# A change to a kernel

A Trainium2 kernel in raw Bass. Each change is traced through the code before it is run; then its result is given, and at the end why.

## The inputs

From the reference program:

~~~python
D_MODEL = 2048
BATCH = 1
SEQ = 256
DEPTH = 1
SSM_WIDTH = D_MODEL // 2
SSM_GROUP = 16
SSM_GROUPS = SSM_WIDTH // SSM_GROUP
SSM_STATE = 64
ATTN_WIDTH = D_MODEL - SSM_WIDTH
HEAD_DIM = 128
N_HEADS = ATTN_WIDTH // HEAD_DIM
DILATED_BRANCHES = ((128, 1), (512, 4), (2048, 16))
FFN_HIDDEN = ((8 * D_MODEL + 3 * 256 - 1) // (3 * 256)) * 256
IN_PROJ_WIDTH = SSM_WIDTH + 3 * ATTN_WIDTH
N_MOD = 6
DT_MIN = 1e-3
DT_MAX = 1e-1
NORM_EPS = 1e-6
MASK_VALUE = -1e30
CHUNK = 64
N_META = 16
D_MIX = D_MODEL
D_POOL = D_MIX // 2
POOL_WINDOWS = (2, 4, 8, 16)
N_POOL_GROUPS = len(POOL_WINDOWS)
POOL_GROUP = D_POOL // N_POOL_GROUPS
D_ATT = D_MIX - D_POOL
N_HEADS_2 = D_ATT // HEAD_DIM
D_IN = D_POOL + 3 * D_ATT + N_HEADS_2
D_FF = ((8 * D_MODEL // 3 + 255) // 256) * 256
Q_BLOCK = 128
EPS = 1e-6
_drawn_inputs = setup_inputs
def setup_inputs(seed=0):
    out = dict(first_inputs(seed))
    for name, value in second_inputs(seed + 1).items():
        if name != "x":
            out[name + "_2"] = value
    return out
def setup_inputs(seed=0):
    import zlib
    import numpy as np
    out = dict(_drawn_inputs(seed))
    spreads = {}
    factors = {'norm1_w': 8.0,
     'ssm_a_re': 64.0,
     'ssm_a_im': 64.0,
     'ssm_log_dt': 64.0,
     'ssm_b_re': 64.0,
     'ssm_b_im': 64.0,
     'ssm_c_re': 64.0,
     'ssm_c_im': 64.0,
     'q_norm_w': 8.0,
     'k_norm_w': 8.0,
     'norm2_w': 8.0,
     'ffn1_norm_2': 11.368,
     'q_norm_2': 128.667,
     'k_norm_2': 101.287,
     'ffn2_norm_2': 10.932,
     'mix_norm_2': 4.001,
     'b_forget_2': 33.024,
     'pool_scale_2': 8.0}
    for name, (base, spread) in spreads.items():
        noise = np.random.default_rng([zlib.crc32(name.encode()), seed]).standard_normal(out[name].shape)
        drawn = base * np.exp(spread * noise) if base else spread * noise
        out[name] = __import__('jax').numpy.asarray(drawn.astype(out[name].dtype))
    for name, factor in factors.items():
        out[name] = (out[name] * factor).astype(out[name].dtype)
    return out
~~~

## The kernel

This version passes the check below. Parts that the changes do not touch are left out, as marked.

~~~python
from contextlib import ExitStack
import numpy as np
import concourse.bass as bass
from concourse import mybir
F32 = mybir.dt.float32
F32R = mybir.dt.float32r
ALU = mybir.AluOpType
ACT = mybir.ActivationFunctionType
AX_X = mybir.AxisListType.X
P = 128
D = 2048
KT = D // P
QUADS = KT // 4
SEQ = 256
META = 16
T = META + SEQ
# ... lines 17 to 19 left out
GROUP = 512
CK = 4
RING = 4
PARTS = (4, 4, 3)
STATES = 64
SSM_TILES = 64 * STATES // P
STEP = 4
# ... lines 27 to 35 left out
SEQ_COLS = slice(META, T)
SHIFT_COLS = slice(META - 2, META)
UP1_COLS = slice(META - 2, T)
V_C, V_N1, V_N2, V_F1, V_MIX, V_F2, V_D, V_PS, V_QK = 0, 16, 32, 48, 64, 80, 96, 104, 112
V_ROWS = 116
SHIFT1, SCALE1, GATE1, SHIFT2, SCALE2, GATE2 = 0, 16, 32, 48, 64, 80
C_IDENT, C_ONES, C_ONEHOT, C_END = 0, 128, 256, 256 + HEADS * HEADS
def constants():
    ident = np.eye(P, dtype=np.float32)
# ... lines 45 to 50 left out
    dist, mult, mask = [], [], []
# ... lines 52 to 69 left out
        self.name, self.iters, self.groups, self.cpg, self.order = name, iters, groups, cpg, order
# ... lines 71 to 73 left out
        self.before = {k: tally[k] for k in "SV"}
# ... lines 75 to 85 left out
def plan():
    tally = {"n": 0, "g": 0, "S": 0, "V": 0}
    ph = []
    def add(name, iters, groups, cpg, order=None):
        ph.append(Phase(tally, name, iters, groups, cpg, order or "S" * (groups * cpg)))
    def ffn(name):
        for i, groups in enumerate(PARTS):
            add(f"{name}.up{i}", groups, 2, 4, "SSSSVSVSSVSV" if name == "ffn1" and i == 0 else None)
            if groups == 4:
# ... lines 95 to 102 stand in the diff
    ffn("ffn2")
    add("w_in_2", 4, 2, 4)
# ... lines 105 to 107 left out
def build(nc, a, out):
    phases = plan()
    byname = {p.name: p for p in phases}
    order = {p.name: i for i, p in enumerate(phases)}
    stack = ExitStack()
    with stack:
# ... lines 114 to 117 left out
        def at(name, shape, dt=F32, offset=None):
            n = 4 * int(np.prod(shape[1:]))
            if offset is None:
                offset = cursor[0]
                cursor[0] += (n + 63) // 64 * 64
                assert cursor[0] <= base + slab_bytes, (name, cursor[0] - base, slab_bytes)
            return nc.alloc_sbuf_tensor_at(name, shape, dt, offset=offset)
        raw = [at(f"raw{i}", [P, CK, GROUP]) for i in range(RING)]
        w_at = cursor[0]
        w_hi = [at(f"w_hi{i}", [P, CK, GROUP], F32R) for i in range(2)]
        w_lo = [at(f"w_lo{i}", [P, CK, GROUP], F32R) for i in range(2)]
        res = at("res", [P, KT, T])
        act_at = cursor[0]
        act_hi = at("act_hi", [P, KT, T], F32R)
        act_lo = at("act_lo", [P, KT, T], F32R)
# ... lines 133 to 135 left out
        two_at = cursor[0]
        sig = at("sig", [P, 4, T])
        val = at("val", [P, 4, T])
        proj_at = cursor[0]
        proj = at("proj", [P, 32, T])
        ssq_at = cursor[0]
        ssq = at("ssq", [P, QUADS, T])
        rstd = at("rstd", [P, T])
        rtmp = at("rtmp", [P, T])
        const = at("const", [P, C_END])
        vecs = at("vecs", [P, V_ROWS])
        mod = at("mod", [P, 96])
        bada = at("bada", [P, 96])
        gain = at("gain", [P, KT])
# ... lines 150 to 154 left out
        ident = const[:, C_IDENT:C_IDENT + P]
# ... lines 156 to 158 left out
        xin = at("xin", [P, 2, D], offset=hid_at)
        metain = at("metain", [META, D], offset=hid_at + 16384)
# ... lines 161 to 172 stand in the diff
            area[which][0] += n
            assert area[which][0] <= area[which][1], name
            return at(name, shape, dt, offset=o)
        bb = over("x", "bb", [P, 2, SSM_TILES, 16])
        ctr = over("x", "ctr", [P, 2, SSM_TILES, 16])
# ... lines 178 to 201 left out
        b_nat = over("t", "b_nat", [P, 2, SSM_TILES, 16])
# ... lines 203 to 210 stand in the diff
        sel_r = at("sel_r", [HEADS, HEADS, P], F32R, offset=area["m"][0] - 4 * HEADS * P)
# ... lines 212 to 231 left out
        mult = at("mult", [P, 384], offset=ssq_at)
# ... lines 233 to 244 left out
        ps = stack.enter_context(nc.psum_tensor("ps", [P, 8, 512], F32))
        def sem(name):
            return stack.enter_context(nc.semaphore(name))
        raw_landed = [sem(f"raw_landed{i}") for i in range(RING)]
        hi_ready, lo_ready = sem("hi_ready"), sem("lo_ready")
        chunk_done = sem("chunk_done")
        bank_free = [sem("bank_free_a"), sem("bank_free_b")]
        sig_ready, glu_mul, hid_step, hid_ready = sem("sig_ready"), sem("glu_mul"), sem("hid_step"), sem("hid_ready")
        gate_mul, next_hi_ready = sem("gate_mul"), sem("next_hi_ready")
        act_ready = sem("act_ready")
        sq_ready, ssq_ready, ssq_sum = sem("sq_ready"), sem("ssq_ready"), sem("ssq_sum")
        ms_ready, root_ready, norm_val, norm_bias = sem("ms_ready"), sem("root_ready"), sem("norm_val"), sem("norm_bias")
        dve_link, act_link, pool_link = sem("dve_link"), sem("act_link"), sem("pool_link")
        const_in, vec_in, x_in, mix_in = sem("const_in"), sem("vec_in"), sem("x_in"), sem("mix_in")
        x_t, vec_t, vec_copied, cond_ready, mod_ready = sem("x_t"), sem("vec_t"), sem("vec_copied"), sem("cond_ready"), sem("mod_ready")
# ... lines 260 to 265 stand in the diff
        fr_step, fr_ready, tab_step, tab_ready, dec_ready, dd_ready = (sem(n) for n in (
            "fr_step", "fr_ready", "tab_step", "tab_ready", "dec_ready", "dd_ready"))
        rot_step, g_ready, h_ready, y_ready = (sem(n) for n in ("rot_step", "g_ready", "h_ready", "y_ready"))
        hs_sq, hs_mm, hs_ms, hs_root, hs_rstd, hs_bc, hs_done = (sem(n) for n in (
# ... lines 270 to 274 left out
        pre_act, pre_pool, par_ready, inverse = sem("pre_act"), sem("pre_pool"), sem("par_ready"), sem("inverse")
        gelu_done, y_split, pool_zero = sem("gelu_done"), sem("y_split"), sem("pool_zero")
# ... lines 277 to 284 left out
        def rows(w, r0, r1):
            return w[r0:r1, :].rearrange("(t p) n -> p t n", p=P)
        ada_rows = rows(a["w_ada"][0], 0, D)
        def w_ada(c, col):
            return ada_rows[:, CK * c:CK * c + CK, bass.ds(col, GROUP)]
        def scale2_chunk(v):
            return w_ada(v % 4, SCALE2 * P + v // 4 * GROUP)
        def first_chunk(j):
# ... lines 293 to 299 stand in the diff
                    w[:, CK * (j % 2):CK * (j % 2) + CK, (j // 2) * GROUP:(j // 2) * GROUP + GROUP]
            if name == "w_out":
                w = rows(a[name][0], 0, D)
                return lambda it, j, v=None: scale2_chunk(4 + v) if v is not None else \
# ... lines 304 to 310 stand in the diff
            part = int(what[-1])
            h0 = GROUP * sum(PARTS[:part])
# ... lines 313 to 353 left out
        def landed(eng, p, it, j):
            eng.wait_ge(raw_landed[j % RING], 16 * (p.n0 // RING + j // RING + 1) + it * (16 * p.body // RING))
        def split_hi(act, p, it, j):
            b = p.order[:j].count("S") % 2
            landed(act, p, it, j)
            n = p.nth(it, j)
            if not (isinstance(n, int) and n < 2):
                act.wait_ge(chunk_done, n - 1)
            act.activation(w_hi[b][:, :, :], raw[j % RING][:, :, :], ACT.Copy).then_inc(hi_ready, 1)
        def split_lo(dve, p, it, j):
            b = p.order[:j].count("S") % 2
            dve.wait_ge(hi_ready, p.nth(it, j) + 1)
            dve.tensor_tensor(w_lo[b][:, :, :], raw[j % RING][:, :, :], w_hi[b][:, :, :].bitcast(F32),
                              ALU.subtract).then_inc(lo_ready, 1)
        def condition(dve, p, it, j, acc, c):
            landed(dve, p, it, j)
            v = p.nth(it, j)
            for t in range(CK):
# ... lines 372 to 376 left out
                else:
                    dve.scalar_tensor_tensor(out=acc, in0=w, scalar=x, in1=acc, op0=ALU.mult, op1=ALU.add).then_inc(acc_step, 1)
        def gather(pe, acc, bank_, col):
            for m in range(4):
                mm = pe.matmul(ps[:, bank_, col + m:col + m + 1], acc[:, P * m:P * m + P], ones[:, 0:1], start=True, stop=True,
                               skip_group_check=True)
# ... lines 383 to 389 stand in the diff
                    stage(evac, late)(p, it, g - 1)
# ... lines 391 to 395 left out
            def body(it, first=False):
                sj = 0
                for j in range(p.body):
                    if first and ahead and p.order[j] == "S" and sj in ahead:
                        ahead[sj]()
                    if p.order[j] == "V":
                        if acc is not None:
# ... lines 403 to 412 stand in the diff
                    split(eng, p, it, j)
# ... lines 414 to 435 left out
        def group_index(p, it, g):
            return 1 + p.g0 // 2 + g // 2 + it * (p.groups // 2)
        def bank(half, cols):
            return ps[:, 4 * half:4 * half + 4, 0:cols.stop - cols.start]
        def counted(sem_, base_):
            return lambda c: (sem_, base_ + c + 1)
        def out_tile(name, half, m, n):
            if name == "w_in":
                return ps[:, 2 * half + m // 2, n * (m % 2):n * (m % 2) + n]
            return ps[:, 4 * half + m, 0:n]
        def products(pe, name, hi, lo, cols, ready, norm=None, beside=None, within=None):
# ... lines 447 to 480 left out
        def token_products(pe, name, hi, lo, ready, after=None):
# ... lines 482 to 507 left out
        def link(eng, which, ins):
            s = {"dve": dve_link, "act": act_link, "pool": pool_link}[which]
            linked[which] += 1
            ins.then_inc(s, 1)
            eng.wait_ge(s, linked[which])
        NORMS = ["norm1", "norm2", "ffn1_2", "mix_2", "ffn2_2"]
        def norm_pe(pe, name, bank_=0):
            i = NORMS.index(name)
            for g in range(QUADS):
                pe.wait_ge(ssq_ready, QUADS * i + g + 1)
                mm = pe.matmul(ps[:, bank_, 0:T], ones, ssq[:, g, :], start=(g == 0), stop=(g == QUADS - 1))
            mm.then_inc(ssq_sum, 1)
# ... lines 520 to 530 stand in the diff
            dve.tensor_scalar(rtmp[:, :], ps[:, bank_, 0:T], 1.0 / D, EPS, ALU.mult, ALU.add).then_inc(ms_ready, 1)
        def root_dve(dve, name):
# ... lines 533 to 556 stand in the diff
            ACT0[nm] = total
# ... lines 558 to 566 left out
        def weight(name, k):
# ... lines 568 to 580 left out
        def next_lo(dve, name, q):
            dve.wait_ge(next_hi_ready, QUADS * list(LATER).index(name) + q + 1)
            for t in range(4):
                k = 4 * q + t
                c = normed_cols(name)
                ins = dve.scalar_tensor_tensor(out=into(name)[1][:, k, c], in0=res[:, k, c], scalar=weight(name, k),
# ... lines 587 to 602 left out
        def scaled_out(dve, p, it, g):
            group_done(dve, p, it, g)
            cols = slice(0, T)
            dst = proj[:, 4 * g:4 * g + 4, cols] if isinstance(it, int) and it == 0 else \
                proj[:, bass.ds(it * (4 * p.groups) + 4 * g, 4), cols]
# ... lines 608 to 630 stand in the diff
            return sum(PARTS) * FFNS.index(f) + sum(PARTS[:int(what[-1])])
# ... lines 632 to 653 left out
        def gate_dve(dve, p, it, g):
# ... lines 655 to 663 left out
            if g == 1:
# ... lines 665 to 671 left out
                if shifted(p):
                    for m in range(4):
                        ins = dve.scalar_tensor_tensor(out=val[:, m, 0:n], in0=val[:, m, 0:n], scalar=up_bias[:, 1, m:m + 1],
                                                       in1=sig[:, m, 0:n], op0=ALU.add, op1=ALU.mult)
                else:
                    ins = dve.tensor_tensor(val[:, :, 0:n], sig[:, :, 0:n], val[:, :, 0:n], ALU.mult)
# ... lines 678 to 743 left out
        def bind(eng, f):
            if isinstance(f, tuple):
                return tuple(bind(eng, e) for e in f)
            return lambda p, it, g: f(eng, p, it, g)
# ... lines 748 to 759 left out
        def ffn_pe(pe, f, ready0, norm=None):
# ... lines 761 to 773 left out
        def ffn_act(act, f, pending, last, norm=None):
            for i in range(len(PARTS)):
# ... lines 776 to 778 left out
                pending = run_phase(act, f"{f}.down{i}", split_hi, bind(act, e), pending,
                                    ahead={4: lambda: rows_act(act, 0), 5: lambda: rows_act(act, 1)} if f == "ffn3" and i == 0 else None)
# ... lines 781 to 783 left out
        def ffn_dve(dve, f, pending, evac, last, norm=None):
            for i in range(len(PARTS)):
                up = run_phase(dve, f"{f}.up{i}", split_lo, bind(dve, gate_dve), pending, accg2 if f == "ffn1" and i == 0 else None,
                               ahead=mean_root(dve, norm) if i == 0 else None)
                def settle(up=up, p=byname[f"{f}.down{i}"]):
                    up()
                    if p.g0:
                        for h in range(2):
                            dve.wait_ge(bank_free[h], p.g0 // 2)
                pending = run_phase(dve, f"{f}.down{i}", split_lo, bind(dve, last if i == len(PARTS) - 1 else evac), settle,
                                    ahead={3: lambda: gate2_dve(dve)} if f == "ffn1" and i == 0 else None)
# ... lines 795 to 801 stand in the diff
            return slice(64 * h, 64 * h + 64)
# ... lines 803 to 806 left out
        def e_view(b, h, r):
# ... lines 808 to 816 stand in the diff
            ins.then_inc(pre_pool, 1)
            pool.wait_ge(pre_pool, pre_steps[0])
        def q_(i):
            return pre[:, i, :]
# ... lines 821 to 881 left out
        def params_turned(act):
            act.wait_ge(par_t, 1)
            act.activation(par[:, P_ZRE:P_ZRE + 3, :], ps[:, 4, T + 64:T + 160].rearrange("p (s t) -> p s t", s=3), ACT.Copy)
            act.activation(row(P_AIM), ps[:, 4, T + 160:T + 192], ACT.Copy)
            act.activation(row(P_PHI), ps[:, 4, T:T + 32], ACT.Copy, scale=float(STEP))
            act.activation(row(P_DEC), ps[:, 4, T + 32:T + 64], ACT.Copy).then_inc(par_ready, 1)
# ... lines 888 to 919 left out
        PRE_STEPS = 32 + 6 + 6 + 1 + 2
        def gate1_acc(dve):
            def acc(quad, c):
                if c == 0 and quad >= 2:
                    dve.wait_ge(mod_sum, 8 + quad - 1)
                return accg1[:, quad % 2, :]
            return acc
        def ssm_pool(pool):
# ... lines 928 to 940 left out
            for i in range(BLOCKS):
# ... lines 942 to 949 left out
                for h in range(2):
                    ins = pool.tensor_tensor(e_view(b, h, 0)[:, :, 0:3, h, :], m0[half_rows(h)], m1[half_rows(h)], ALU.subtract)
# ... lines 952 to 956 left out
                for h in range(2):
                    ins = pool.tensor_tensor(e_view(b, h, 1)[:, :, 0:3, h, :], m0[half_rows(h)], m1[half_rows(h)], ALU.add)
# ... lines 959 to 969 left out
        def e_slots(act, i):
            b = i % 2
            if i >= 2:
                act.wait_ge(k_ps, i - 1)
            for h in range(2):
                for r in range(2):
                    ins = act.activation(e_view(b, h, r)[:, :, 3, h, :], bb[half_rows(h), r, four(i), :], ACT.Copy)
            ins.then_inc(e_slot, 1)
# ... lines 978 to 987 left out
        def tables(act, i):
# ... lines 989 to 996 left out
            act.activation(cs[:, :, :], ab[:, :, :], ACT.Sin, scale=-TWO_PI, bias=half_pi[:, :]).then_inc(tab_ready, 1)
# ... lines 998 to 1008 stand in the diff
                    act.wait_ge(s_ready, i)
                act.activation(bt[:, :, :, :].rearrange("p r t n -> p r (t n)"), ps[:, 5:7, :], ACT.Copy).then_inc(bt_ready, 1)
# ... lines 1011 to 1036 left out
        def states_in(dve, i):
            dve.wait_ge(s_ready, i + 1)
            dve.wait_ge(tab_ready, i + 1)
            dve.wait_ge(dec_ready, i + 1)
            if i:
                dve.wait_ge(h_ready, i)
            bu = ps[:, 4, :].rearrange("p (r n) -> p r n", r=2)
            dve.tensor_tensor(flat(t1), bu, both(cs), ALU.mult)
            dve.tensor_tensor(flat(t2), bu[:, ::-1, :], both(sn), ALU.mult).then_inc(rot_step, 1)
            dve.wait_ge(rot_step, 4 * i + 1)
            dve.tensor_tensor(t1[:, 0, :, :], t1[:, 0, :, :], t2[:, 0, :, :], ALU.add)
            dve.tensor_tensor(t1[:, 1, :, :], t1[:, 1, :, :], t2[:, 1, :, :], ALU.subtract).then_inc(rot_step, 1)
            dve.wait_ge(rot_step, 4 * i + 2)
            for r in range(2):
                ins = dve.tensor_tensor_scan(flat(gg)[:, r, :], dec[:, :, :].rearrange("p t n -> p (t n)"), flat(t1)[:, r, :],
                                             0.0, ALU.mult, ALU.add)
            ins.then_inc(rot_step, 1)
        def states_out(dve, i):
            dve.wait_ge(rot_step, 4 * i + 3)
            dve.tensor_tensor(flat(t1), flat(gg), both(cs), ALU.mult)
            dve.tensor_tensor(flat(t2), flat(gg)[:, ::-1, :], both(sn), ALU.mult).then_inc(rot_step, 1)
            dve.wait_ge(rot_step, 4 * i + 4)
            if i:
                dve.wait_ge(y_mm, i)
            dve.tensor_tensor(hh[:, 0, :, :], t1[:, 0, :, :], t2[:, 0, :, :], ALU.subtract)
            dve.tensor_tensor(hh[:, 1, :, :], t1[:, 1, :, :], t2[:, 1, :, :], ALU.add).then_inc(h_ready, 1)
        def c_powers(dve, i):
# ... lines 1064 to 1077 left out
            for h in range(2):
                dve.tensor_tensor(c_view(h, 0)[:, :, 1:5, h, :], m0[half_rows(h)], m1[half_rows(h)], ALU.add)
# ... lines 1080 to 1092 stand in the diff
            if m in GATE1_AT:
                g = GATE1_AT.index(m)
                pe.wait_ge(acc_step, CK * (byname["w_in"].before["V"] + 4 * g + 4))
                gather(pe, accg1[:, g % 2, :], 7, SEQ + 4 * g)
# ... lines 1097 to 1103 stand in the diff
                b = i % 2
                small_sums(pe, m, i)
# ... lines 1106 to 1111 left out
                        mm = pe.transpose(ps[:, 5 + r, P * t:P * t + P], eb[:, b, r, t, :], ident)
                mm.then_inc(bt_ps, 1)
# ... lines 1114 to 1120 stand in the diff
                        for r in range(2):
                            mm = pe.matmul(ps[:, 4, SEQ * r + STEPS * t:SEQ * r + STEPS * t + STEPS], bt[:, r, t, :], proj[:, i, step_cols(t)],
# ... lines 1123 to 1133 left out
            if slot == 2:
                if i >= 2:
                    pe.wait_ge(y_ready, i - 1)
                if i:
                    pe.wait_ge(t_ready, i)
                    pe.wait_ge(h_ready, i)
                    for t in range(4):
                        o = STEPS * t
                        pe.matmul(ps[:, 7, o:o + STEPS], tt[:, t, :], proj[:, i - 1, step_cols(t)], start=True, stop=False)
# ... lines 1143 to 1153 stand in the diff
            if m == 31:
# ... lines 1155 to 1161 stand in the diff
        def heads_pe(pe, m):
            n = HEADS_AT.index(m)
            pe.wait_ge(hs_sq, n + 1)
            for e in range(4):
                for s_ in range(2):
                    c = SEQ + 32 + 16 * (n // 2) + 8 * s_ + 4 * (n % 2) + e
                    mm = pe.matmul(ps[:, 7, c:c + 1], proj[:, 24 + e, META + P * s_:META + P * s_ + P], ones[:, 0:1],
# ... lines 1169 to 1175 stand in the diff
                dve.wait_ge(hs_root, 1)
                link(dve, "dve", dve.reciprocal(hs[:, 2, :], hs[:, 2, :]))
                link(dve, "dve", dve.tensor_tensor(hs[:, 3, :], hs[:, 2, :], hs[:, 2, :], ALU.mult))
# ... lines 1179 to 1185 stand in the diff
            def _(sp):
                sp.dma_start(vin[V_C:V_C + 16, :], a["c"].rearrange("a (t p) -> (a t) p", p=P)).then_inc(vec_in, 16)
                for row, nm in ((V_N1, "norm1_w"), (V_N2, "norm2_w"), (V_F1, "ffn1_norm_2"), (V_MIX, "mix_norm_2"), (V_F2, "ffn2_norm_2")):
                    sp.dma_start(vin[row:row + 16, :], a[nm].rearrange("a (t p) -> (a t) p", p=P)).then_inc(vec_in, 16)
# ... lines 1190 to 1199 left out
            def _(act):
# ... lines 1201 to 1224 left out
                def squares(qs):
                    for q in qs:
# ... lines 1227 to 1229 left out
                        act.activation(v[:, :, :], res[:, 4 * q:4 * q + 4, :], ACT.Square).then_inc(sq_ready, 1)
                squares((0, 1))
                act.wait_ge(mix_in, 16 * 4)
                act.activation(ldt[:, 2:4], ldt[:, 0:2], ACT.Exp).then_inc(pre_act, 1)
# ... lines 1234 to 1255 stand in the diff
            @block.gpsimd
            def _(pool):
# ... lines 1258 to 1287 stand in the diff
                dve.wait_ge(mod_sum, 16)
                dve.tensor_tensor(mod[:, GATE1:GATE1 + 32], ps[:, 7, SEQ:SEQ + 32], bada[:, GATE1:GATE1 + 32], ALU.add)
            @block.tensor
            def _(pe):
# ... lines 1292 to 1303 left out
                    mm.then_inc(x_t, 1)
# ... lines 1305 to 1347 stand in the diff
        UNITS = [(h, qt) for h in range(HEADS) for qt in range(2)]
# ... lines 1349 to 2154 left out
~~~

## The check

Each version is built for the chip and then run in the instruction-level simulator with its race detector on. The run must end, and the outputs must be finite and agree with the reference within bounds. A version can fail by a data race, a semaphore race, a deadlock, NaN or inf, wrong values, a read of memory that it has not written, or a refusal by the build. The simulator fills memory that was never written with NaN and refuses most reads of bytes that still belong to an earlier tile.

## Change 1, to the kernel above

~~~diff
--- before.py
+++ after.py
@@ -95,8 +95,8 @@
                 add(f"{name}.down{i}", 2, 2, 4)
             else:
                 add(f"{name}.down{i}", 1, 4, groups)
-    add("ada1", 8, 0, 4, "VVVV")
-    add("w_in", 4, 2, 4, "SV" * 8)
+    add("ada1", 1, 2, 4, "VVVVVVVVSS" * 4)
+    add("w_in", 1, 6, 4, "SVSVSVV" * 8)
     add("glu", 1, 2, 2, "SV" * 4)
     add("w_out", 1, 4, 4, "SVVSVSVSVSVVSV" + "SV" * 4 + "S" * 6)
     ffn("ffn1")
@@ -161,12 +161,12 @@
         vin = at("vin", [V_ROWS, P], offset=hid_at + 24576)
         badain = at("badain", [96, P], offset=hid_at + 24576 + 512)
         rows_ = at("rows_", [P, 2, D], offset=proj_at)
-        acc1 = at("acc1", [P, 8, GROUP], offset=proj_at)
         accg1 = at("accg1", [P, 2, GROUP], offset=proj_at + 28 * 4 * T)
         accg2 = at("accg2", [P, 4, GROUP], offset=proj_at)
         accb2 = at("accb2", [P, 4, GROUP], offset=act_at)
         area = {"h": [hid_at, hid_at + 25600], "x": [hid_at + 25600, two_at], "q": [ssq_at, ssq_at + 6 * 4 * T],
-                "s": [two_at, two_at + 8704], "t": [act_at, act_at + 34816]}
+                "s": [two_at, two_at + 8704], "t": [proj_at + 8 * 4 * T, proj_at + 28 * 4 * T],
+                "c": [proj_at, proj_at + 8 * 4 * T], "n": [ssq_at, ssq_at + 4 * 4 * T]}
         def over(which, name, shape, dt=F32):
             n = (4 * int(np.prod(shape[1:])) + 63) // 64 * 64
             o = area[which][0]
@@ -203,8 +203,8 @@
         b_tmp = over("t", "b_tmp", [P, 2, SSM_TILES, 16])
         pre = over("t", "pre", [32, 19, P])
         ldt = over("t", "ldt", [32, 4])
-        c_nat = over("t", "c_nat", [P, 2, 8, STATES])
-        cd = over("t", "cd", [P, 16, 2, STATES])
+        c_nat = over("n", "c_nat", [P, 2, 8, STATES])
+        cd = over("c", "cd", [P, 16, 2, STATES])
         cond32 = over("t", "cond32", [P, KT, 32])
         area["m"] = [hid_at, two_at + 8704]
         sel = over("m", "sel", [HEADS, HEADS, P])
@@ -260,6 +260,7 @@
         res_in, acc_step, mod_sum, mod_read = (sem(n) for n in ("res_in", "acc_step", "mod_sum", "mod_read"))
         acc_copied, cond_zero = sem("acc_copied"), sem("cond_zero")
         gain_ready, shift_in = sem("gain_ready"), sem("shift_in")
+        quad_read, c_read = sem("quad_read"), sem("c_read")
         par_t, c_turned, c_ready = (sem(n) for n in ("par_t", "c_turned", "c_ready"))
         e_mul, e_pow, e_slot, c_mul, c_pow, c_slot = (sem(n) for n in ("e_mul", "e_pow", "e_slot", "c_mul", "c_pow", "c_slot"))
         bt_ps, bt_ready, k_ps, t_ready, s_ready, y_mm = (sem(n) for n in ("bt_ps", "bt_ready", "k_ps", "t_ready", "s_ready", "y_mm"))
@@ -293,7 +294,13 @@
             return (j % 2, j // 2) if j < 8 else (2 + (j - 8) // 4, (j - 8) % 4)
         def source(name):
             if name == "ada1":
-                return lambda it, j: w_ada(j, it * GROUP)
+                w = rows(a["w_in"][0], 0, D)
+                def ada1(it, j, v=None):
+                    if v is None:
+                        return w[:, CK * (j // 2):CK * (j // 2) + CK, GROUP * (j % 2):GROUP * (j % 2) + GROUP]
+                    quad, part = divmod(v // 4, 2)
+                    return w_ada(v % 4, ((SCALE1, SHIFT1)[part]) * P + GROUP * quad)
+                return ada1
             if name == "glu":
                 w = rows(a["ssm_w_glu"][0], 0, HALFW)
                 return lambda it, j, v=None: scale2_chunk(v) if v is not None else \
@@ -304,7 +311,8 @@
                     w[:, CK * first_chunk(j)[1]:CK * first_chunk(j)[1] + CK, GROUP * first_chunk(j)[0]:GROUP * first_chunk(j)[0] + GROUP]
             if name == "w_in":
                 w = rows(a[name][0], 0, D)
-                return lambda it, j, v=None: w_ada(v % 4, GATE1 * P + (it * 2 + v // 4) * GROUP) if v is not None else w[:, CK * (j % 4):CK * (j % 4) + CK, bass.ds((j // 4) * GROUP + it * (2 * GROUP), GROUP)]
+                return lambda it, j, v=None: w_ada(v % 4, GATE1 * P + v // 4 * GROUP) if v is not None else \
+                    w[:, CK * (j % 4):CK * (j % 4) + CK, GROUP * (2 + j // 4):GROUP * (2 + j // 4) + GROUP]
             ffn, what = name.split(".")
             names = {"ffn1": ("w_ffn_gate", "w_ffn_up", "w_ffn_down"), "ffn2": ("ffn1_w_gate_2", "ffn1_w_up_2", "ffn1_w_down_2"),
                      "ffn3": ("ffn2_w_gate_2", "ffn2_w_up_2", "ffn2_w_down_2")}[ffn]
@@ -383,7 +391,7 @@
             mm.then_inc(mod_sum, 1)
         def acc_of(buf, it):
             return buf[:, it, :] if isinstance(it, int) else buf[:, bass.ds(it, 1), :].rearrange("p a n -> p (a n)")
-        def run_phase(eng, name, split, evac, pending, acc=None, norm=False, ahead=None, peel=1, beside=None):
+        def run_phase(eng, name, split, evac, pending, acc=None, ahead=None, peel=1, beside=None):
             p = byname[name]
             def settle(it, g, first, late):
                 if g:
@@ -403,10 +411,6 @@
                             v = p.order[:j].count("V")
                             quad = it * (p.per["V"] // 4) + v // 4
                             condition(eng, p, it, j, acc(quad, v % 4) if callable(acc) else acc_of(acc, quad), v % 4)
-                        continue
-                    if first and norm and sj == 1:
-                        pending(lambda: split(eng, p, it, j))
-                        sj += 1
                         continue
                     if sj % p.cpg == 1:
                         settle(it, sj // p.cpg, first, 0)
@@ -520,11 +524,10 @@
         def root_act(act, name):
             act.wait_ge(ms_ready, NORMS.index(name) + 1)
             act.activation(rstd[:, :], rtmp[:, :], ACT.Sqrt).then_inc(root_ready, 1)
-        def norm_act(act, name, shift=None):
-            i = NORMS.index(name)
-            for k in range(KT):
+        def norm_act(act, q):
+            for k in range(4 * q, 4 * q + 4):
                 act.wait_ge(norm_val, k + 1)
-                act.activation(act_hi[:, k, :], (val, sig)[k // 4 % 2][:, k % 4, :], ACT.Identity, bias=mod[:, shift + k:shift + k + 1]).then_inc(norm_bias, 1)
+                act.activation(act_hi[:, k, :], (val, sig)[q % 2][:, k % 4, :], ACT.Identity, bias=mod[:, SHIFT1 + k:SHIFT1 + k + 1]).then_inc(norm_bias, 1)
         def mean_dve(dve, name, bank_=0):
             i = NORMS.index(name)
             dve.wait_ge(ssq_sum, i + 1)
@@ -533,24 +536,20 @@
             i = NORMS.index(name)
             dve.wait_ge(root_ready, i + 1)
             link(dve, "dve", dve.reciprocal(rstd[:, :], rstd[:, :]))
-        def norm_dve(dve, name, weight, w0, shift, second):
-            for q in range(QUADS):
-                v = (val, sig)[q % 2]
-                if q >= 2:
-                    dve.wait_ge(act_ready, ACT0[name] + q - 1)
-                for t in range(4):
-                    k = 4 * q + t
-                    dve.scalar_tensor_tensor(out=v[:, t, :], in0=res[:, k, :], scalar=weight[:, w0 + k:w0 + k + 1],
-                                             in1=rstd[:, :], op0=ALU.mult, op1=ALU.mult).then_inc(norm_val, 1)
-                for t in range(4):
-                    k = 4 * q + t
-                    dve.wait_ge(norm_val, k + 1)
-                    dve.wait_ge(norm_bias, k + 1)
-                    ins = dve.scalar_tensor_tensor(out=act_lo[:, k, :], in0=v[:, t, :], scalar=mod[:, shift + k:shift + k + 1],
-                                                   in1=act_hi[:, k, :].bitcast(F32), op0=ALU.add, op1=ALU.subtract)
-                ins.then_inc(act_ready, 1)
-                if q == 0:
-                    second()
+        def norm_dve(dve, q, second):
+            v = (val, sig)[q % 2]
+            if q >= 2:
+                dve.wait_ge(act_ready, ACT0["norm1"] + q - 1)
+            for k in range(4 * q, 4 * q + 4):
+                dve.scalar_tensor_tensor(out=v[:, k % 4, :], in0=res[:, k, :], scalar=gain[:, k:k + 1],
+                                         in1=rstd[:, :], op0=ALU.mult, op1=ALU.mult).then_inc(norm_val, 1)
+            second()
+            for k in range(4 * q, 4 * q + 4):
+                dve.wait_ge(norm_val, k + 1)
+                dve.wait_ge(norm_bias, k + 1)
+                ins = dve.scalar_tensor_tensor(out=act_lo[:, k, :], in0=v[:, k % 4, :], scalar=mod[:, SHIFT1 + k:SHIFT1 + k + 1],
+                                               in1=act_hi[:, k, :].bitcast(F32), op0=ALU.add, op1=ALU.subtract)
+            ins.then_inc(act_ready, 1)
         ACT0 = {}
         total = 0
         for nm, k in (("norm1", 4), ("mix1", 2), ("norm2", 4), ("ffn1_2", 4), ("mix_2", 4), ("ffn2_2", 4)):
@@ -608,23 +607,25 @@
             dve.tensor_tensor(dst, bank(g % 2, cols), per_token(cols), ALU.mult).then_inc(bank_free[g % 2], 1)
         def step_cols(t):
             return slice(META + STEPS * t, META + STEPS * t + STEPS)
+        def half_tiles(half):
+            return ps[:, 2 * half:2 * half + 2, :].rearrange("p b (q n) -> p (b q) n", q=2)
+        def drive_out(act, g):
+            act.wait_ge(chunk_done, 7 + g)
+            src = half_tiles(g)
+            for t in range(4):
+                for j in range(STEP):
+                    ins = act.activation(proj[32 * j:32 * j + 32, 4 * g:4 * g + 4, step_cols(t)],
+                                         src[32 * t:32 * t + 32, :, j:SEQ:STEP], ACT.Copy)
+            ins.then_inc(bank_free[g], 1)
         def copy_out(act, p, it, g):
             group_done(act, p, it, g)
-            cols = SEQ_COLS
-            src = ps[:, 2 * (g % 2):2 * (g % 2) + 2, :].rearrange("p b (q n) -> p (b q) n", q=2)
-            if it == 0:
-                for t in range(4):
-                    for j in range(STEP):
-                        ins = act.activation(proj[32 * j:32 * j + 32, 4 * g:4 * g + 4, step_cols(t)],
-                                             src[32 * t:32 * t + 32, :, j:SEQ:STEP], ACT.Copy)
-                ins.then_inc(bank_free[g % 2], 1)
-                return
-            k = it * 4 * p.groups + 4 * g
+            src = half_tiles(g % 2)
+            k = 8 + 4 * g
             if k == 24:
                 act.wait_ge(hs_mm, 4)
             if k == 28:
                 act.wait_ge(mod_sum, 16)
-            act.activation(proj[:, k:k + 4, cols], src, ACT.Copy).then_inc(bank_free[g % 2], 1)
+            act.activation(proj[:, k:k + 4, SEQ_COLS], src, ACT.Copy).then_inc(bank_free[g % 2], 1)
         FFNS = ("ffn1", "ffn2", "ffn3")
         def hid0(p):
             f, what = p.name.split(".")
@@ -795,7 +796,7 @@
             return pending
         SSM_IN = 16 * 8
         BLOCKS = SSM_TILES // 4
-        BASE = 5
+        SLOT_AT = (8, 9, 10, 11, 12, 13, 14, 15, 16, 17, 18, 19, 19, 20, 21, 22, 23, 24, 24, 25, 26, 27, 28, 29, 29, 30, 31)
         def four(i):
             return slice(4 * i, 4 * i + 4)
         def half_rows(h):
@@ -808,9 +809,8 @@
             return eb[half_rows(h), b, r, :, :].rearrange("p t (s g c) -> p t s g c", g=2, c=16)
         def c_view(h, r):
             return cp[half_rows(h), r, :, :].rearrange("p t (s g c) -> p t s g c", g=2, c=16)
-        def ssm_turn(m, lag):
-            e = m - lag - BASE
-            return (e // 3, e % 3) if e >= 0 else (-1, -1)
+        def ssm_turns(m):
+            return [divmod(e, 3) for e, at_ in enumerate(SLOT_AT) if at_ == m]
         pre_steps = [0]
         def pstep(pool, ins):
             pre_steps[0] += 1
@@ -998,11 +998,9 @@
             src = par[:, P_DEC, four(i)].rearrange("p (t o) -> p t o", o=1).broadcast_to([P, 4, STEPS - 1])
             act.activation(dec[:, :, 1:STEPS], src, ACT.Copy).then_inc(dec_ready, 1)
         def ssm_act(act, m):
-            if m == 3:
-                act.wait_ge(pool_zero, 2)
-                act.wait_ge(pre_pool, PRE_STEPS)
-                e_slots(act, 0)
-            i, slot = ssm_turn(m, 1)
+            for i, slot in ssm_turns(m - 1):
+                ssm_act_turn(act, i, slot)
+        def ssm_act_turn(act, i, slot):
             if slot == 0 and i < BLOCKS:
                 act.wait_ge(bt_ps, i + 1)
                 if i:
@@ -1080,13 +1078,13 @@
                 ins = dve.tensor_tensor(c_view(h, 1)[:, :, 1:5, h, :], m2[half_rows(h)], m3[half_rows(h)], ALU.subtract)
             ins.then_inc(c_pow, 1)
         def ssm_dve(dve, m):
-            i, slot = ssm_turn(m, 1)
-            if slot == 0 and i:
-                states_out(dve, i - 1)
-            if slot == 1 and i < BLOCKS:
-                states_in(dve, i)
-            if slot == 2 and i < BLOCKS:
-                c_powers(dve, i)
+            for i, slot in ssm_turns(m - 1):
+                if slot == 0 and i:
+                    states_out(dve, i - 1)
+                if slot == 1 and i < BLOCKS:
+                    states_in(dve, i)
+                if slot == 2 and i < BLOCKS:
+                    c_powers(dve, i)
         def small_sums(pe, m, i):
             if i >= 2:
                 pe.wait_ge(y_ready, i - 1)
@@ -1097,7 +1095,9 @@
             if m in HEADS_AT:
                 heads_pe(pe, m)
         def ssm_pe(pe, m):
-            i, slot = ssm_turn(m, 0)
+            for i, slot in ssm_turns(m):
+                ssm_pe_turn(pe, m, i, slot)
+        def ssm_pe_turn(pe, m, i, slot):
             if slot == 0 and i == BLOCKS:
                 small_sums(pe, m, i)
             if slot == 0 and i < BLOCKS:
@@ -1114,7 +1114,7 @@
             if slot == 1:
                 if i < BLOCKS:
                     pe.wait_ge(bt_ready, i + 1)
-                    pe.wait_ge(bank_free[i // 4], group_index(byname["w_in"], 0, i // 4) + 1)
+                    pe.wait_ge(bank_free[i // 4], group_index(byname["ada1"], 0, i // 4) + 1)
                     if i:
                         pe.wait_ge(rot_step, 4 * (i - 1) + 1)
                     for t in range(4):
@@ -1143,11 +1143,11 @@
                         for r in range(2):
                             mm = pe.matmul(ps[:, 7, o + 1:o + STEPS], cp[:, r, t, 32:160], hh[:, r, t, 0:STEPS - 1], start=False, stop=(r == 1))
                     mm.then_inc(y_mm, 1)
-        HEADS_AT = (17, 20, 23, 26)
+        HEADS_AT = (17, 19, 24, 27)
         def heads_act(act, m):
             n = {14: 0, 18: 1, 22: 2, 25: 3}.get(m)
             if n is not None:
-                act.wait_ge(bank_free[n % 2], group_index(byname["w_in"], (n + 2) // 2, n % 2) + 1)
+                act.wait_ge(bank_free[n % 2], group_index(byname["w_in"], 0, n) + 1)
                 if n:
                     act.wait_ge(hs_mm, n)
                 act.activation(proj[:, 24:28, SEQ_COLS], proj[:, 8 + 4 * n:12 + 4 * n, SEQ_COLS], ACT.Square).then_inc(hs_sq, 1)
@@ -1155,7 +1155,7 @@
                 act.wait_ge(hs_ms, 1)
                 act.activation(hs[:, 2, :], hs[:, 1, :], ACT.Sqrt).then_inc(hs_root, 1)
         def sums_act(act, m):
-            if m == 29:
+            if m == 30:
                 act.wait_ge(hs_mm, 4)
                 act.wait_ge(y_mm, BLOCKS - 1)
                 act.activation(hs[:, 0, :], ps[:, 7, SEQ + 32:SEQ + 64], ACT.Copy).then_inc(hs_read, 1)
@@ -1169,7 +1169,7 @@
                                    start=True, stop=True, skip_group_check=True)
             mm.then_inc(hs_mm, 1)
         def heads_dve(dve, m):
-            if m == 30:
+            if m == 31:
                 dve.wait_ge(hs_read, 1)
                 dve.tensor_scalar(hs[:, 1, :], hs[:, 0, :], 1.0 / P, EPS, ALU.mult, ALU.add).then_inc(hs_ms, 1)
             if m == 32:
@@ -1179,7 +1179,7 @@
                 link(dve, "dve", dve.tensor_tensor(hs[:, 3, :], hs[:, 3, :], hs[:, 1, :], ALU.mult))
                 link(dve, "dve", dve.tensor_scalar(hs[:, 3, :], hs[:, 3, :], -0.5, 1.5, ALU.mult, ALU.add))
                 dve.tensor_tensor(hs[:, 4, :], hs[:, 2, :], hs[:, 3, :], ALU.mult).then_inc(hs_rstd, 1)
-        GATE1_AT = (5, 8, 14, 17, 20, 26, 29)
+        GATE1_AT = (11, 14, 17, 22, 24, 27, 29)
         block = nc.Block()
         with block:
             @block.sync
@@ -1234,22 +1234,40 @@
                 for r, nm in enumerate(("ssm_b_re", "ssm_b_im")):
                     act.dma_start(b_nat[:, r, :, :], a[nm][0].rearrange("(t g) n c -> (g n) t c", g=2)).then_inc(mix_in, 16)
                 squares((2, 3))
-                for r, nm in enumerate(("ssm_c_re", "ssm_c_im")):
-                    act.dma_start(c_nat[:, r, :, :], a[nm][0].rearrange("(i g) c n -> (g c) i n", g=8)).then_inc(mix_in, 16)
                 params_act(act)
-                act.wait_ge(mix_in, SSM_IN)
-                act.activation(cd[:, :, :, :], c_nat[:, :, :, :].rearrange("p r i (o n) -> p (r i) o n", o=1).broadcast_to([P, 16, 2, STATES]),
-                               ACT.Copy).then_inc(pre_act, 1)
-                act.wait_ge(c_turned, 1)
-                for r in range(2):
+                root_act(act, "norm1")
+                ada = byname["ada1"]
+                def c_turned_out(b):
+                    r, half = divmod(b, 2)
+                    act.wait_ge(c_turned, b + 1)
                     for h in range(2):
-                        src = ps[half_rows(h), 2 * r:2 * r + 2, :].rearrange("p b (i q) -> p (b i) q", q=32)[:, :, 16 * h:16 * h + 16]
-                        ins = act.activation(ctr[half_rows(h), r, :, :], src, ACT.Copy, scale=(1.0, -1.0)[r])
-                ins.then_inc(c_ready, 1)
-                params_turned(act)
-                root_act(act, "norm1")
-                flush = run_phase(act, "w_in", split_hi, bind(act, copy_out), lambda: norm_act(act, "norm1", 0), peel=4,
-                                  beside=lambda m: (sums_act(act, m), ssm_act(act, m), heads_act(act, m)))
+                        src = ps[half_rows(h), 6 + b % 2, :].rearrange("p (i q) -> p i q", q=32)[:, :, 16 * h:16 * h + 16]
+                        ins = act.activation(ctr[half_rows(h), r, 16 * half:16 * half + 16, :], src, ACT.Copy, scale=(1.0, -1.0)[r])
+                    ins.then_inc(*((c_ready, 1) if b == 3 else (c_read, 1)))
+                for q in range(QUADS):
+                    split_hi(act, ada, 0, 10 * q + 8)
+                    norm_act(act, q)
+                    split_hi(act, ada, 0, 10 * q + 9)
+                    if q == 0:
+                        for r, nm in enumerate(("ssm_c_re", "ssm_c_im")):
+                            act.dma_start(c_nat[:, r, :, :], a[nm][0].rearrange("(i g) c n -> (g c) i n", g=8)).then_inc(mix_in, 16)
+                        params_turned(act)
+                        act.wait_ge(mix_in, SSM_IN)
+                        act.activation(cd[:, :, :, :], c_nat[:, :, :, :].rearrange("p r i (o n) -> p (r i) o n", o=1).broadcast_to([P, 16, 2, STATES]),
+                                       ACT.Copy).then_inc(pre_act, 1)
+                    if q in (1, 2):
+                        c_turned_out(2 * q - 2)
+                        c_turned_out(2 * q - 1)
+                act.wait_ge(pool_zero, 2)
+                act.wait_ge(pre_pool, PRE_STEPS)
+                e_slots(act, 0)
+                def beside(m):
+                    sums_act(act, m)
+                    ssm_act(act, m)
+                    heads_act(act, m)
+                    if m in (8, 9):
+                        drive_out(act, m - 8)
+                flush = run_phase(act, "w_in", split_hi, bind(act, copy_out), None, beside=lambda m: beside(m + 8))
                 ssm_act(act, 32)
                 split_hi(act, byname["glu"], 0, 0)
                 flush()
@@ -1258,30 +1276,39 @@
                 ssm_pool(pool)
             @block.vector
             def _(dve):
-                for g in range(8):
+                ada = byname["ada1"]
+                def strip_copy(g):
                     dve.wait_ge(acc_step, 4 * CK * (g + 1))
-                    dve.tensor_copy(acc1[:, g, :], ps[:, 7 - g % 2, :]).then_inc(acc_copied, 1)
-                    if g == 2:
-                        dve.wait_ge(pre_pool, 6)
-                        dve.reciprocal(q_(13), q_(13)).then_inc(inverse, 1)
-                    if g == 3:
-                        mean_dve(dve, "norm1", 4)
-                        root_dve(dve, "norm1")
+                    if g >= 2:
+                        dve.wait_ge(mod_sum, g - 1)
+                    dve.tensor_copy(accg1[:, g % 2, :], ps[:, 7 - g % 2, :]).then_inc(acc_copied, 1)
+                strip_copy(0)
                 dve.wait_ge(vec_copied, 2)
                 scale = float(P) ** -0.5
                 dve.scalar_tensor_tensor(out=qk_gain[:, 1:2], in0=vecs[:, V_QK:V_QK + 1], scalar=scale, in1=vecs[:, V_QK + 1:V_QK + 2],
                                          op0=ALU.mult, op1=ALU.mult)
                 dve.tensor_scalar(qk_gain[:, 2:3], vecs[:, V_QK + 2:V_QK + 3], scale, None, ALU.mult)
                 dve.tensor_copy(qk_gain[:, 3:4], vecs[:, V_QK + 3:V_QK + 4])
-                dve.wait_ge(mod_sum, 8)
+                dve.wait_ge(pre_pool, 6)
+                dve.reciprocal(q_(13), q_(13)).then_inc(inverse, 1)
+                mean_dve(dve, "norm1", 4)
+                root_dve(dve, "norm1")
+                for q in range(QUADS):
+                    if q:
+                        strip_copy(2 * q)
+                    strip_copy(2 * q + 1)
+                    dve.wait_ge(mod_sum, 2 * q + 2)
+                    four_ = slice(4 * q, 4 * q + 4)
+                    link(dve, "dve", dve.tensor_tensor(gain[:, four_], ps[:, 5, 8 * q:8 * q + 4], bada[:, SCALE1 + 4 * q:SCALE1 + 4 * q + 4], ALU.add))
+                    dve.tensor_tensor(mod[:, SHIFT1 + 4 * q:SHIFT1 + 4 * q + 4], ps[:, 5, 8 * q + 4:8 * q + 8],
+                                      bada[:, SHIFT1 + 4 * q:SHIFT1 + 4 * q + 4], ALU.add).then_inc(quad_read, 1)
+                    link(dve, "dve", dve.tensor_scalar(gain[:, four_], gain[:, four_], 1.0, None, ALU.add))
+                    link(dve, "dve", dve.tensor_tensor(gain[:, four_], gain[:, four_], vecs[:, V_N1 + 4 * q:V_N1 + 4 * q + 4], ALU.mult))
+                    dve.wait_ge(quad_read, q + 1)
+                    norm_dve(dve, q, lambda: split_lo(dve, ada, 0, 10 * q + 8))
+                    split_lo(dve, ada, 0, 10 * q + 9)
                 dve.wait_ge(pre_pool, PRE_STEPS)
-                dve.tensor_tensor(mod[:, 0:32], ps[:, 5, 0:32], bada[:, 0:32], ALU.add).then_inc(bank_free[1], 1)
-                dve.wait_ge(bank_free[1], 1)
-                dve.tensor_scalar(gain[:, :], mod[:, 16:32], 1.0, None, ALU.add).then_inc(bank_free[0], 1)
-                dve.wait_ge(bank_free[0], 1)
-                link(dve, "dve", dve.tensor_tensor(gain[:, :], gain[:, :], vecs[:, V_N1:V_N1 + 16], ALU.mult))
-                run_phase(dve, "w_in", split_lo, nothing, lambda second: norm_dve(dve, "norm1", gain, 0, 0, second), gate1_acc(dve), norm=True,
-                          peel=4, beside=lambda m: (ssm_dve(dve, m), heads_dve(dve, m)))
+                run_phase(dve, "w_in", split_lo, nothing, None, gate1_acc(dve), beside=lambda m: (ssm_dve(dve, m + 8), heads_dve(dve, m + 8)))
                 ssm_dve(dve, 32)
                 heads_dve(dve, 32)
                 split_lo(dve, byname["glu"], 0, 0)
@@ -1305,43 +1332,80 @@
                 for t in range(KT):
                     mm = pe.transpose(ps[:, 6, META * t:META * t + META], metain[:, P * t:P * t + P], ident[0:META, 0:META])
                 mm.then_inc(x_t, 1)
-                def square_sums(qs):
-                    for q in qs:
+                def square_sums():
+                    for q in range(QUADS):
                         pe.wait_ge(sq_ready, q + 1)
                         for t in range(4):
                             mm = pe.matmul(ps[:, 4, 0:T], ones, (sig, val)[q % 2][:, t, :], start=(q == 0 and t == 0), stop=(q == QUADS - 1 and t == 3))
                             if t == 2 and q == QUADS - 1:
                                 mm.then_inc(ssq_ready, 1)
                         mm.then_inc(ssq_ready if q < QUADS - 1 else ssq_sum, 1)
-                def c_turns():
-                    pe.wait_ge(res_in, QUADS)
-                    pe.wait_ge(pre_act, 8)
-                    for r in range(2):
-                        for i in range(BLOCKS):
-                            mm = pe.transpose(ps[:, 2 * r + i // 4, P * (i % 4):P * (i % 4) + P], cd[:, 8 * r + i, :, :].rearrange("p d n -> p (d n)"), ident)
+                def c_turns(b):
+                    r, half = divmod(b, 2)
+                    if b == 0:
+                        pe.wait_ge(pre_act, 8)
+                    for i in range(4):
+                        mm = pe.transpose(ps[:, 6 + b % 2, P * i:P * i + P], cd[:, 8 * r + 4 * half + i, :, :].rearrange("p d n -> p (d n)"), ident)
                     mm.then_inc(c_turned, 1)
+                ada = byname["ada1"]
+                def strips(g, js):
+                    q, part = divmod(g, 2)
+                    for j in js:
+                        if j == 0 and g >= 2:
+                            pe.wait_ge(acc_copied, g - 1)
+                        if j == 0 and g >= 5:
+                            pe.wait_ge(*((c_read, g - 4) if g < 8 else (c_ready, 1)))
+                        n = 10 * q + 4 * part + j
+                        landed(pe, ada, 0, n)
+                        for t in range(CK):
+                            pe.matmul(ps[32 * t:32 * t + 32, 7 - g % 2, :], cond32[:, CK * j + t, :], raw[n % RING][:, t, :],
+                                      start=(j == 0), stop=(j == 3)).then_inc(acc_step, 1)
+                def group_sum(g):
+                    pe.wait_ge(acc_copied, g + 1)
+                    if g >= 2:
+                        pe.wait_ge(quad_read, g // 2)
+                    gather(pe, accg1[:, g % 2, :], 5, 4 * g)
+                def first_in(n):
+                    c, g = divmod(n, 2)
+                    if c == 0:
+                        pe.wait_ge(res_in, QUADS + 1)
+                    pe.wait_ge(act_ready, ACT0["norm1"] + c + 1)
+                    pe.wait_ge(lo_ready, n + 1)
+                    for t, m in [(t, m) for t in range(CK) for m in range(4)]:
+                        k = CK * c + t
+                        o = out_tile("w_in", g, m, SEQ)
+                        whi, wlo = w_hi[n % 2][:, t, P * m:P * m + P], w_lo[n % 2][:, t, P * m:P * m + P]
+                        hi_, lo_ = act_hi[:, k, SEQ_COLS], act_lo[:, k, SEQ_COLS]
+                        pe.matmul(o, whi, hi_, start=(k == 0 and m % 2 == 0), stop=False)
+                        pe.matmul(o, whi, lo_, start=False, stop=False)
+                        mm = pe.matmul(o, wlo, hi_, start=False, stop=(k == KT - 1 and m % 2 == 1))
+                    mm.then_inc(chunk_done, 1)
                 pe.wait_ge(cond_ready, 2)
-                for g in range(8):
-                    if g == 1:
-                        pe.wait_ge(res_in, QUADS + 1)
-                    if g >= 2:
-                        pe.wait_ge(acc_copied, g - 1)
-                    for j in range(4):
-                        landed(pe, byname["ada1"], g, j)
-                        for t in range(CK):
-                            pe.matmul(ps[32 * t:32 * t + 32, 7 - g % 2, :], cond32[:, CK * j + t, :], raw[j % RING][:, t, :],
-                                      start=(j == 0), stop=(j == 3)).then_inc(acc_step, 1)
-                    if g:
-                        pe.wait_ge(acc_copied, g)
-                        gather(pe, acc1[:, g - 1, :], 5, 4 * (g - 1))
-                    if g < 2:
-                        square_sums((2 * g, 2 * g + 1))
-                    if g == 4:
-                        c_turns()
+                strips(0, range(4))
+                square_sums()
+                pe.wait_ge(res_in, QUADS + 1)
+                strips(1, range(4))
+                group_sum(0)
+                group_sum(1)
+                for q in range(1, QUADS):
+                    first_in(2 * q - 2)
+                    strips(2 * q, (0, 1))
+                    first_in(2 * q - 1)
+                    strips(2 * q, (2, 3))
+                    if q == 1:
                         params_pe(pe)
-                pe.wait_ge(acc_copied, 8)
-                gather(pe, acc1[:, 7, :], 5, 28)
-                products(pe, "w_in", act_hi, act_lo, SEQ_COLS, counted(act_ready, ACT0["norm1"]), beside=lambda m: ssm_pe(pe, m))
+                    else:
+                        c_turns(2 * q - 4)
+                    strips(2 * q + 1, (0,))
+                    group_sum(2 * q)
+                    if q > 1:
+                        c_turns(2 * q - 3)
+                    strips(2 * q + 1, (1, 2, 3))
+                    group_sum(2 * q + 1)
+                first_in(6)
+                first_in(7)
+                pe.wait_ge(c_ready, 1)
+                products(pe, "w_in", act_hi, act_lo, SEQ_COLS, counted(act_ready, ACT0["norm1"]), beside=lambda m: ssm_pe(pe, m + 8))
                 pe.wait_ge(y_ready, BLOCKS)
                 pe.wait_ge(acc_step, CK * (byname["w_in"].before["V"] + 32))
                 gather(pe, accg1[:, 1, :], 7, SEQ + 28)
~~~

### Trace

1. Hunks in order.
- `plan`: `ada1` becomes 1 pass, 2 groups, 40 chunks (32 V, 8 S). `w_in` becomes 1 pass, 6 groups, 56 chunks (24 S, 32 V).
- Areas: `acc1` goes. "t" moves into `proj` tiles 8 to 27, and new "c" and "n" hold `cd` and `c_nat`.
- Semaphores `quad_read`, `c_read` are new.
- `source`: `ada1` serves `w_in` rows and SCALE1/SHIFT1 strips; `w_in` starts at column group 2.
- `run_phase` loses `norm`; `norm_act` and `norm_dve` go per quad.
- `drive_out` is new (banks 0 to 3, `proj` 0 to 7, `bank_free`); `copy_out` writes tile 8 on.
- `SLOT_AT` and `ssm_turns` replace `BASE`; the slot 1 wait names `ada1`.
- `HEADS_AT`, `GATE1_AT` and the sums positions shift.
- ACT, DVE and PE prologues are rewritten. DVE loses two operations that increment `bank_free[1]` and `bank_free[0]`.

2. Counts. `ada1`: "VVVVVVVVSS" * 4 gives S = 8 = 2*4. `w_in`: "SVSVSVV" * 8 gives S = 24 = 6*4 and V = 32. Bodies 40 and 56 both divide by RING = 4. Groups before `glu` are 2 + 6 = 8, the same as the earlier 4*2.

3. Space. Visible "t": `b_nat` 4096, `b_tmp` 4096, `pre` 9728, `ldt` 64, `cond32` 2048, sum 20032 of 20*1088 = 21760. Unseen members of "t" could use 1728 more; the old layout had 34816 - 32320 = 2496 left. The left-out lines decide that. `cd` takes 8192 of 8704, `c_nat` 4096 of 4352.

4. Is `cd` overwritten by `drive_out` too early? `drive_out(0)` waits `chunk_done` 7, set by `first_in(6)`, which PE runs after `c_turns(3)`. Matmuls complete in program order, so the reads are over.

5. Banks 6 and 7 shared by strips and `c_turns`. At q = 2, `c_turns(0)` writes bank 6 after `group_sum(3)` waited `acc_copied` 4, so strip 3 is out. `strips(5,(0,))` rewrites bank 6 after `c_read` 1. `c_turns(1)` writes bank 7 after `acc_copied` 5. At q = 3, strip 6 waits `c_read` 2 and strip 7 waits `c_read` 3. All four turns are read, and the last increments `c_ready`. No collision here.

6. Bank 5: can PE gather while DVE reads? DVE reads at q after `mod_sum` 2q+2, and the next gather passes `pe.wait_ge(quad_read, g // 2)`: g = 2 needs 1, g = 6 needs 3. The `quad_read` increment is on the second read, and `link` orders the first. `accg1` reuse: `strip_copy(g)` waits `mod_sum` g-1, so slot g-2 has been gathered.

7. Does the prologue make progress? ACT at q = 0 splits 8 and 9 and runs norm quad 0, then waits in `params_turned` on PE. PE passes `first_in(0)`, strips(2), `first_in(1)` and reaches `params_pe`; its own waits are left out. ACT at q = 1 stops in `c_turned_out(0)` until PE reaches q = 2, which needs `act_ready` 2 and `lo_ready` 4, both already fed. `split_hi` for n = 7 waits `chunk_done` 6, given by `first_in(5)`. The printed lines reach the end of q = 3.

8. `bank_free` counts. `group_index` returns `1 + p.g0 // 2 + g // 2 + it * (p.groups // 2)`. The leading 1 must be matched by an increment. In the passing code that was `.then_inc(bank_free[1], 1)` on the `mod` add and `.then_inc(bank_free[0], 1)` on the gain. There, `w_in` had g0 = 0: index 1 before group 0, and index 2 after its `copy_out`, so slot 1 waited for 2.

9. Did another increment exist earlier, making those two redundant? The old code writes `mod`, then does `dve.wait_ge(bank_free[1], 1)` and reads `mod` for `gain`. The Trainium skill (VectorE: DVE Perf Modes) says same-engine order does not make a read after a write safe, so that wait had to be the ordering. It orders only if the semaphore stood at 0 before. The same holds for `bank_free[0]` before the `link` on `gain`. So each started at 0.

10. The new code removes both. The new DVE block uses `link` and `quad_read` instead, and no added line increments `bank_free` except `drive_out`: `ins.then_inc(bank_free[g], 1)`. After `drive_out(0)` and `drive_out(1)`, `bank_free` = [1, 1].

11. The waiters. PE slot 1 of block 0 has e = 1, and `SLOT_AT[1]` = 9, so it runs in `ssm_pe(pe, 9)`, local chunk 1 of `w_in`. It executes `pe.wait_ge(bank_free[i // 4], group_index(byname["ada1"], 0, i // 4) + 1)`. `ada1` has g0 = 0 from tally `"g": 0`, i = 0, so the value is 1 + 0 + 0 + 1 = 2. The semaphore holds 1.

12. Can a later increment supply the missing one? The next on `bank_free[0]` is `copy_out` of `w_in` group 0. It follows `group_done`, which needs that group's four chunks, global chunks 8 to 11. PE is stopped near chunk 9, so `chunk_done` cannot reach 12. ACT waits for PE's chunk and PE waits for ACT's copy: a cycle. If `products` (left out) itself waits for `group_index` before group 0, that is 1 + 2//2 = 2 against 1, and PE stops even earlier.

13. Could the offset be absorbed elsewhere? `heads_act` for n = 0 waits `group_index(w_in, 0, 0) + 1` = 3, while the total after `drive_out` and `copy_out` is 2. It is short by the same one and agrees with the reading of step 8.

14. Turn schedule, briefly. Slot 0 falls on m = 8, 11, 14, 17, 19, 22, 24, 27, 29; every `GATE1_AT` and `HEADS_AT` value is among them. Quad 6 needs V 28 by local chunk 21, which is exactly met. Sums at m = 30 wait `y_mm` 7, given at m = 29. Of this, only slot 0 at m = 8 is reached.

15. Weighing. The shortage of one `bank_free` increment is certain on every schedule and stops PE at the start of `w_in`. The space total and pool ordering rest on unseen lines and remain only possible. The forecast is a deadlock: PE waits for `bank_free[0]` to reach 2 while ACT waits for chunks that PE never issues.

Verdict before the run: it deadlocks (chance of passing: 5 in 100).

### Result

The version deadlocked.

~~~text
DeadlockException: Deadlock detected!
simulate(): machine quiescent with 21 timeline(s) still parked — deadlock:
  core 0 I-1143: parked on SemWait { wait: SyncWait { sync_type: semaphore, id: 163, ant_name: Some("tab_ready"), wait_mode: sem_ge_imm, wait_value: Some(1), wait_reg: None }, receive_overhead_ns: 35 }
  core 0 I-1445: parked on SemWait { wait: SyncWait { sync_type: semaphore, id: 104, ant_name: Some("hi_ready"), wait_mode: sem_ge_imm, wait_value: Some(11), wait_reg: None }, receive_overhead_ns: 7 }
  core 0 I-254: parked on SemWait { wait: SyncWait { sync_type: semaphore, id: 105, ant_name: Some("lo_ready"), wait_mode: sem_ge_imm, wait_value: Some(11), wait_reg: None }, receive_overhead_ns: 0 }
  core 0 I-2753: parked on SemWait { wait: SyncWait { sync_type: semaphore, id: 107, ant_name: Some("bank_free_a"), wait_mode: sem_ge_imm, wait_value: Some(2), wait_reg: None }, receive_overhead_ns: 12 }
  core 0 I-532: parked on SemWait { wait: SyncWait { sync_type: semaphore, id: 106, ant_name: Some("chunk_done"), wait_mode: sem_ge_imm, wait_value: Some(9), wait_reg: None }, receive_overhead_ns: 8 }
[cut]
~~~

## Trying a fix

Steps 8 to 13 found it: `bank_free_a` is parked at 2 with only `drive_out` counted; the stops at `chunk_done` 9 and `hi_ready` 11 follow. The list is cut. One opening increment per half, `bank_free_b` included, must return, leaving every `group_index` wait unchanged.

~~~diff
--- before.py
+++ after.py
@@ -1288,6 +1288,6 @@
                 dve.scalar_tensor_tensor(out=qk_gain[:, 1:2], in0=vecs[:, V_QK:V_QK + 1], scalar=scale, in1=vecs[:, V_QK + 1:V_QK + 2],
                                          op0=ALU.mult, op1=ALU.mult)
-                dve.tensor_scalar(qk_gain[:, 2:3], vecs[:, V_QK + 2:V_QK + 3], scale, None, ALU.mult)
-                dve.tensor_copy(qk_gain[:, 3:4], vecs[:, V_QK + 3:V_QK + 4])
+                dve.tensor_scalar(qk_gain[:, 2:3], vecs[:, V_QK + 2:V_QK + 3], scale, None, ALU.mult).then_inc(bank_free[0], 1)
+                dve.tensor_copy(qk_gain[:, 3:4], vecs[:, V_QK + 3:V_QK + 4]).then_inc(bank_free[1], 1)
                 dve.wait_ge(pre_pool, 6)
                 dve.reciprocal(q_(13), q_(13)).then_inc(inverse, 1)
~~~

Each half then stands at 2 after `drive_out`, and at 3 after its first `copy_out`, as `heads_act` expects. The two increments precede the norm work that feeds `first_in`, so they come before `drive_out` and no printed wait counts one without the other. No space changes. The remaining risk is a second fault in the turn schedule or the shared areas, which the stop at the start of `w_in` may have hidden. Chance of passing: 77 in 100.

The patched version passed the check.

The run confirms that the opening increments were the missing ones, and no second fault showed; the patched version was not run on a chip. The patch cures the fault: the two increments are the first of each half, on `qk_gain` writes that carried none. It gives up no part of the change. Dropping the leading 1 of `group_index` is another place, but left-out lines may depend on it.

## Why change 1 failed

The rule is in `group_index`: its leading 1 demands from each `bank_free` semaphore one increment beyond those of its groups. Before the change, the `mod` and `gain` adds supplied it while also ordering DVE's own reads. ACT's wait is that of `split_hi` for n = 10, so the first chunk of `w_in` never completed, and PE likely stood at the start of group 0 in the left-out `products`. A chip would hang too: no remaining increment can precede the wait.

The trace in hindsight. The forecast was right. Steps 8, 9 and 12 decided it and hold, as does the count of step 10 after the two `drive_out` calls. Step 10 is wrong that no added line except `drive_out` increments `bank_free`: the rewritten last line of `copy_out` does so too, and step 12 counts it. Step 11 follows the state matmuls' wait at m = 9, but `chunk_done` below 9 points to the alternative of step 12, group 0 of `w_in` at 1 + 2//2 = 2. That alternative rested on the left-out `products`. Step 13 recounts correctly: 3 awaited, 2 available; with the patch 1 + 1 + 1 = 3. The space doubt of step 3 and the waits in `params_pe` of step 7 rested on left-out lines. The failing version built and ran past all eight `first_in` chunks, and the patched version passed, which settles both for this check.

To carry over. When a change removes or replaces an instruction that also increments a shared semaphore, recount every wait threshold on that semaphore, including a constant offset such as the leading 1 in `group_index`.
